# A change to a kernel

A Trainium2 kernel in raw Bass. Each change is traced through the code before it is run; then its result is given, and at the end why.

## The inputs

From the reference program:

~~~python
D_MODEL = 1024
BATCH = 1
SEQ = 512
DEPTH = 2
N_A_LAYERS = DEPTH // 2
N_B_LAYERS = DEPTH - N_A_LAYERS
CONV_WIDTH = 3
D_FF = 2816
N_HEADS = 8
QK_NOPE_DIM = 128
QK_ROPE_DIM = 64
V_HEAD_DIM = 128
Q_LORA_RANK = 512
KV_LORA_RANK = 256
ROPE_THETA = 10000.0
RMS_EPS = 1e-6
Q_BLOCK = 128
DEPTH_2 = 1
HEAD_DIM = 64
A_GROUPS = 4
A_WIDTH = A_GROUPS * HEAD_DIM
CHUNK = 128
B_HEADS = 6
B_WIDTH = B_HEADS * HEAD_DIM
DIL_PAIRS = ((128, 1), (512, 4), (2048, 16))
C_HEADS_PER_GROUP = 2
C_GROUPS = len(DIL_PAIRS)
C_HEADS = C_GROUPS * C_HEADS_PER_GROUP
C_WIDTH = C_HEADS * HEAD_DIM
C_DILATIONS = tuple(d for (w, d) in DIL_PAIRS for _ in range(C_HEADS_PER_GROUP))
N_OFFSETS = DIL_PAIRS[0][0] // DIL_PAIRS[0][1] + 1
MIX_WIDTH = A_WIDTH + B_WIDTH + C_WIDTH
IN_WIDTH = 2 * A_WIDTH + 3 * B_WIDTH + 3 * C_WIDTH
EPS = 1e-6
N_MOD = 6
_drawn_inputs = setup_inputs
def setup_inputs(seed=0):
    out = dict(first_inputs(seed))
    for name, value in second_inputs(seed + 1).items():
        if name != "x":
            out[name + "_2"] = value
    return out
def setup_inputs(seed=0):
    import zlib
    import numpy as np
    out = dict(_drawn_inputs(seed))
    spreads = {}
    factors = {'b_mix_norm': 8.0,
     'b_q_norm': 8.0,
     'kv_in_norm': 8.0,
     'kv_norm': 8.0,
     'ffn_norm': 2.939,
     'g_sgu_2': 5.374,
     'conv_b_2': 4.281,
     'b_sp_2': 2.811}
    for name, (base, spread) in spreads.items():
        noise = np.random.default_rng([zlib.crc32(name.encode()), seed]).standard_normal(out[name].shape)
        drawn = base * np.exp(spread * noise) if base else spread * noise
        out[name] = __import__('jax').numpy.asarray(drawn.astype(out[name].dtype))
    for name, factor in factors.items():
        out[name] = (out[name] * factor).astype(out[name].dtype)
    return out
~~~

## The kernel

This version passes the check below. Parts that the changes do not touch are left out, as marked.

~~~python
from contextlib import ExitStack
import numpy as np
import concourse.bass as bass
from concourse import mybir
F32 = mybir.dt.float32
F32R = mybir.dt.float32r
I32 = mybir.dt.int32
BF16 = mybir.dt.bfloat16
ACT = mybir.ActivationFunctionType
ALU = mybir.AluOpType
AX_X = mybir.AxisListType.X
P = 128
D = 1024
KD = D // P
S = 512
D_FF = 2816
FF = D_FF // P
HEADS = 8
NOPE, ROPE, VD = 128, 64, 128
Q_LORA, KV_LORA = 512, 256
KQ, KKV = Q_LORA // P, KV_LORA // P
# ... lines 22 to 24 left out
HD = 64
A_W, B_W, C_W = 256, 384, 384
GROUPS = A_W // HD
B_HEADS = B_W // HD
# ... lines 29 to 74 left out
def build(nc, w_tiles, ada_tiles, c_in, x_in, vec_in, const_in, rope_in, mask1_in, mask2_in, gsgu_in, wsp_in, pos_in, out):
    T0, M0, DONE_T, DONE_M = schedule()
# ... lines 77 to 80 left out
    with ctx:
        def sb(name, shape, dt=F32, stack=ctx):
            return stack.enter_context(nc.sbuf_tensor(name, shape, dt))
        def sem(name):
            return ctx.enter_context(nc.semaphore(name))
        X = sb("X", [P, KD, S])
        XH = sb("XH", [P, KD, S], F32R)
        XL = sb("XL", [P, KD, S], F32R)
# ... lines 89 to 93 left out
        cos_t = sb("cos_t", [P, S])
        sin_t = sb("sin_t", [P, S])
        rb = sb("rb", [P, S])
        rbl = sb("rbl", [P, S])
        acc = sb("acc", [P, S])
        SQ = sb("SQ", [P, 2, S])
        AT = sb("AT", [P, 2, S])
        RA = sb("RA", [P, S])
        RB = sb("RB", [P, S])
# ... lines 103 to 105 left out
        epsc = sb("epsc", [P, 1])
        gsgu = sb("gsgu", [P, A_W])
# ... lines 108 to 115 left out
        HH = sb("HH", [P, FF, S], F32R, st)
        HL = sb("HL", [P, FF, S], F32R, st)
# ... lines 118 to 123 left out
        QXH = sb("QXH", [P, KD, S], F32R, st)
        QXL = sb("QXL", [P, KD, S], F32R, st)
# ... lines 126 to 128 left out
        VT = sb("VT", [P, HEADS, S], F32, st)
# ... lines 130 to 133 left out
        st2 = ExitStack()
        CL = sb("CL", [P, KKV, S], F32, st2)
        CLH = sb("CLH", [P, KKV, S], F32R, st2)
        CLL = sb("CLL", [P, KKV, S], F32R, st2)
        QL = sb("QL", [P, KQ, S], F32, st2)
# ... lines 139 to 144 left out
        BV = sb("BV", [P, 4, B_W], F32, st)
        CV0 = sb("CV0", [P, 4, P], F32, st)
        CV12 = sb("CV12", [P, 4, 2 * P], F32, st)
        WS = sb("WS", [P, GROUPS, P], F32, st)
        MK1 = sb("MK1", [P, 4, S], F32, st)
        MK2 = sb("MK2", [P, 2 * P], F32, st)
        posi = sb("posi", [P, S], I32, st)
        st2 = ExitStack()
        U = sb("U", [P, 4, A_W], F32, st2)
        VV = sb("VV", [P, 4, A_W], F32, st2)
        VN = sb("VN", [P, 4, A_W], F32, st2)
        YA = sb("YA", [P, 4, A_W], F32, st2)
# ... lines 157 to 170 stand in the diff
        st.close()
# ... lines 172 to 177 stand in the diff
        s_lo = sem("s_lo")
        s_pe = sem("s_pe")
        s_ev = sem("s_ev")
        s_ada_in = [sem(f"s_ada_in{i}") for i in range(2)]
        s_ada = sem("s_ada")
        s_cact = sem("s_cact")
        s_set = sem("s_set")
        s_x = sem("s_x")
# ... lines 186 to 195 left out
        s_nb = sem("s_nb")
# ... lines 197 to 207 left out
        s_auxev = sem("s_auxev")
        s_lh = sem("s_lh")
        s_ll = sem("s_ll")
        s_qk = sem("s_qk")
# ... lines 212 to 222 left out
        s_ws = sem("s_ws")
        s_arg = sem("s_arg")
        s_trig = sem("s_trig")
        s_gelu = sem("s_gelu")
        s_vs = sem("s_vs")
        s_vr = sem("s_vr")
        s_vn = sem("s_vn")
        s_mixed = sem("s_mixed")
        s_ya = sem("s_ya")
        s_y2h = sem("s_y2h")
        s_y2l = sem("s_y2l")
        s_z = sem("s_z")
        s_zb = sem("s_zb")
        s_ln = sem("s_ln")
        s_sp = sem("s_sp")
        s_r = sem("s_r")
        s_wa = sem("s_wa")
        s_w = sem("s_w")
        s_bo = sem("s_bo")
# ... lines 242 to 247 stand in the diff
        s_co = sem("s_co")
        s_fin = sem("s_fin")
        s_out = sem("s_out")
        block = ctx.enter_context(nc.Block())
        def vcol(name, i):
            first = V[name][0]
            return vec[:, first + i:first + i + 1] if isinstance(i, int) else vec[:, bass.ds(i + first, 1)]
        def cc(name):
            return cst[:, C[name][0]:C[name][0] + C[name][1]]
        def at(t, i):
            return t[:, i, :] if isinstance(i, int) else t[:, bass.ds(i, 1), :].rearrange("p a b -> p (a b)")
        def f32(ap):
            return ap.bitcast(F32)
        ADA_AT = ((0, 1), (2,), (3, 4), (5,))
        NORM_CHUNKS = [KD, KD, KD, KKV, KQ, KD, KD, KD, KD]
        N_A, N_F0, N_KV, N_LK, N_LQ, N_F1, N_FIN, N_F2, N_END = range(9)
        SQ0 = [sum(NORM_CHUNKS[:i]) for i in range(10)]
        E_A, E_F0, E_KV, E_Q, E_F1, E_M2, E_F2 = range(7)
# ... lines 266 to 268 left out
        N_TOK = 2 * (A_W // P) + C_W // P + B_W // P
        AUX_YA = AUX_2 + N_TOK + 2 * (C_W // P)
        BLOCKS_A = 4 * HEADS
        BLOCKS_B = 4 * B_HEADS
        class Chain:
# ... lines 274 to 285 left out
            def link(self, ins):
                self.step(ins)
                self.wait()
# ... lines 289 to 342 left out
            def before(i):
                for k in range(RAW):
                    lo(i * RAW + k, k)
# ... lines 346 to 356 left out
        def _(act):
# ... lines 358 to 477 left out
            for a in range(BLOCKS_A + 1):
                if a < BLOCKS_A:
                    L = (a % 4 + 1) * P
# ... lines 481 to 483 left out
                    nc.scalar.activation(PB[a % 4][:, 0:L], ps[SB[a % 4]][:, 0:L], ACT.Exp,
                                         bias=stat[:, 1, a:a + 1], scale=MLA_SCALE,
                                         accum_out=stat[:, 2, a:a + 1]).then_inc(s_p, 1)
                b = a - 1
                if b >= 0:
                    L = (b % 4 + 1) * P
                    act.wait_ge(s_rs, b + 1)
                    nc.scalar.activation(PB[b % 4][:, 0:L], PB[b % 4][:, 0:L], ACT.Copy,
                                         scale=stat[:, 3, b:b + 1]).then_inc(s_pn, 1)
# ... lines 493 to 499 left out
            act.dma_start(MK1[:, :, :], mask1_in).then_inc(s_in["mask"], 16)
            act.dma_start(MK2[:, :], mask2_in).then_inc(s_in["mask"], 16)
            act.dma_start(WS[:, :, :], wsp_in).then_inc(s_in["wsp"], 16)
            act.dma_start(posi[:, :], pos_in).then_inc(s_in["pos"], 16)
            act.wait_ge(s_ms, 1)
            nc.scalar.activation(rb[:, :], rb[:, :], ACT.Sqrt).then_inc(s_root, 1)
            nc.scalar.activation(acc[:, :], acc[:, :], ACT.Sqrt, bias=epsc[:, :], scale=1.0 / D).then_inc(s_root, 1)
            def modulated(nb0, shift):
                for m in range(KD):
                    act.wait_ge(s_nb, nb0 + m + 1)
                    nc.scalar.activation(XH[:, m, :], AT[:, m % 2, :], ACT.Identity,
                                         bias=mod[:, shift * KD + m:shift * KD + m + 1]).then_inc(s_xh, 1)
            modulated(NB_M2, 0)
            act.wait_ge(s_arg, 1)
            nc.scalar.activation(sin_t[:, :], RA[:, :], ACT.Sin, scale=vcol("sin_sign", 0)).then_inc(s_trig, 1)
            act.wait_ge(s_arg, 2)
            nc.scalar.activation(cos_t[:, :], RB[:, :], ACT.Sin).then_inc(s_trig, 1)
            for k in range(22):
                ahead(T0["IN2"] + k)
                if k == 6:
# ... lines 520 to 528 stand in the diff
            nc.scalar.preload_act_table_set("natural_log_exp_and_others")
            def weight(b):
                N = (b % 4 + 1) * P
# ... lines 532 to 566 stand in the diff
            modulated(NB_F2, 3)
            up(2, "UP2", True)
            residual("DN2", 3, None, N_END)
            root(N_END, D, rb)
        @block.vector
        def _(dve):
            ch = Chain(dve, s_dve)
            v = nc.vector
            v.memset(epsc[:, :], EPS).then_inc(s_set, 1)
# ... lines 576 to 583 left out
            def inverse(n, dst):
                dve.wait_ge(s_root, n + 1 + (n > N_FIN))
                v.reciprocal(dst[:, :], dst[:, :]).then_inc(s_rb, 1)
                dve.wait_ge(s_rb, n + 1)
                ch.link(v.memset(acc[:, :], 0.0))
            def lo_half(dst_h, dst_l, src, g, done_h, sem_l):
                dve.wait_ge(*done_h)
                v.scalar_tensor_tensor(dst_l, src, g, f32(dst_h), ALU.mult, ALU.subtract).then_inc(sem_l, 1)
            def product(M, i=0, per=0):
                dve.wait_ge(s_pe, i * per + DONE_M[M])
            def residual(phase, tiles_per_m, e, gname, n, gate=None, beside=None, second=False):
                per = 4 * tiles_per_m
                def body(i):
                    for k in range(4):
# ... lines 598 to 600 left out
                        if gate is None:
                            ins = v.tensor_tensor(at(X, m), bank, at(X, m), ALU.add)
                        else:
                            g = gm[:, gate, m:m + 1] if isinstance(m, int) else \
                                gm[:, gate, :][:, bass.ds(m, 1)]
                            ins = v.scalar_tensor_tensor(at(X, m), bank, g, at(X, m), ALU.mult, ALU.add)
# ... lines 607 to 621 left out
            def up(f, phase, deferred):
                w = f"ffn_conv{f}"
                zero_pads()
                def body(i):
                    for j in range(2):
                        jj = i * 2 + j
                        for half, (pad, dst) in enumerate(((TG, CG), (TU, CU))):
                            M = M0[phase] + 2 * j + half
# ... lines 630 to 705 left out
            def to_aux(aux, M, scale=None, by=None):
# ... lines 707 to 709 left out
                if by is not None:
                    ins = v.tensor_tensor(AT[:, aux % 2, :], ps[M % 4][:, :], by[:, :], ALU.mult)
# ... lines 712 to 732 left out
            for k in range(KKV):
                product(M0["DKV"] + k)
                v.tensor_tensor(CL[:, k, :], ps[(M0["DKV"] + k) % 4][:, :], rb[:, :], ALU.mult).then_inc(s_ev, 1)
                add_square(N_LK, k, k)
            to_aux(AUX_KR, M0["DKV"] + KKV, by=rb)
            inverse(N_LK, rbl)
            for m in range(KKV):
                v.tensor_tensor(CL[:, m, :], CL[:, m, :], rbl[:, :], ALU.mult).then_inc(s_nb, 1)
            for m in range(KKV):
                lo_half(CLH[:, m, :], CLL[:, m, :], CL[:, m, :], vcol("kv_norm", m), (s_lh, m + 1), s_ll)
            dve.wait_ge(s_in["rope"], 32)
            rope(AUX_KR, KR[:, :])
            for k in range(KQ):
# ... lines 746 to 756 stand in the diff
                    product(M)
                    v.tensor_copy(KN[:, h, :], ps[M % 4][:, :]).then_inc(s_ev, 1)
# ... lines 759 to 764 stand in the diff
                v.tensor_copy(QN[:, h, :], ps[M % 4][:, :]).then_inc(s_ev, 1)
                if h < 2:
                    take(AUX_V + HEADS - 2 + h, VT[:, HEADS - 2 + h, :])
            for p in range(HEADS // 2):
                to_aux(AUX_QR + p, M0["UQ"] + HEADS + p)
                if p >= 1:
                    rope(AUX_QR + p - 1, QR[:, p - 1, :])
            rope(AUX_QR + HEADS // 2 - 1, QR[:, HEADS // 2 - 1, :])
            dve.wait_ge(s_in["const"], 16)
            v.tensor_copy(mask16[:, 0, :], cc("ident")).then_inc(s_m16, 1)
            v.tensor_copy(mask16[:, 1, :], cc("causal_neg")).then_inc(s_m16, 1)
            def head_lo(h):
                dve.wait_ge(s_oh, h + 1)
                v.tensor_tensor(OL[:, h, :], ps[h % 2][:, :], f32(OH[:, h, :]), ALU.subtract).then_inc(s_ol, 1)
            for a in range(BLOCKS_A + 3):
                if a < BLOCKS_A:
                    L = (a % 4 + 1) * P
# ... lines 782 to 786 left out
                if 0 <= b:
                    L = (b % 4 + 1) * P
# ... lines 789 to 812 left out
            v.tensor_tensor(rbl[:, :], rbl[:, :], rb[:, :], ALU.mult).then_inc(s_rb, 1)
            dve.wait_ge(s_rb, N_FIN + 1)
            def modulated(e, nb0, row, shift, r):
                for m in range(KD + 1):
                    if m < KD:
                        if m >= 2:
                            dve.wait_ge(s_xl, KD * e + m - 1)
                        v.scalar_tensor_tensor(AT[:, m % 2, :], X[:, m, :], gm[:, row, m:m + 1], r[:, :],
                                               ALU.mult, ALU.mult).then_inc(s_nb, 1)
                    if m >= 1:
                        k = m - 1
                        dve.wait_ge(s_xh, KD * e + k + 1)
                        v.scalar_tensor_tensor(XL[:, k, :], AT[:, k % 2, :],
# ... lines 826 to 845 stand in the diff
                ch.link(v.scalar_tensor_tensor(dst[:, :], acc[:, :], -part1, rbl[:, :], ALU.mult, ALU.add))
                ch.link(v.scalar_tensor_tensor(dst[:, :], acc[:, :], -part2, dst[:, :], ALU.mult, ALU.add))
# ... lines 848 to 854 stand in the diff
                    to_aux(aux, M)
                elif k < N_TOK + 3:
                    to_aux(aux, M, scale=QK_SCALE)
                elif k < N_TOK + 6:
                    to_aux(aux, M)
                else:
                    product(M)
                    v.tensor_scalar(FT[:, k - N_TOK, :], ps[M % 4][:, :], QK_SCALE if k < N_TOK + 9 else 1.0, None,
                                    ALU.mult).then_inc(s_ev, 1)
            def blocks(bank):
                return bank[:, :].rearrange("p (n f) -> p n f", n=4)
            def in_take(k):
                aux = AUX_2 + k
                if k < 2:
                    take(aux, VV[:, :, k * P:(k + 1) * P], blocks)
                elif k < 4:
                    take(aux, U[:, :, (k - 2) * P:(k - 1) * P], blocks)
                elif k == 4:
                    take(aux, CV0[:, :, :], blocks)
                elif k < 7:
                    take(aux, CV12[:, :, (k - 5) * P:(k - 4) * P], blocks)
                elif k < 10:
                    take(aux, BV[:, :, (k - 7) * P:(k - 6) * P], blocks)
                elif k < 16:
# ... lines 879 to 941 stand in the diff
                v.tensor_tensor(XL[:, 5:8, r::4], ps[6 + r % 2][:, 0:3 * P].rearrange("p (c q) -> p c q", c=3),
                                f32(XH[:, 5:8, r::4]), ALU.subtract).then_inc(s_y2l, 1)
            for u in range(8 + 2):
# ... lines 945 to 950 stand in the diff
                    v.tensor_scalar(cstat[:, 1, u:u + 1], cstat[:, 0, u:u + 1], -1.0, None, ALU.mult)\
                        .then_inc(s_cm, 1)
# ... lines 953 to 968 stand in the diff
            modulated(E_F2, NB_F2, 1, 3, rb)
            up(2, "UP2", False)
            residual("DN2", 3, None, None, N_END, gate=3)
            inverse(N_END, rb)
            for m in range(KD):
                v.scalar_tensor_tensor(X[:, m, :], X[:, m, :], vcol("g_final", m), rb[:, :], ALU.mult, ALU.mult)\
                    .then_inc(s_fin, 1)
        @block.tensor
        def _(pe):
            mm = nc.tensor.matmul
            def tile_ready(t, i=0, per=0):
                pe.wait_ge(s_lo, i * per + (t + 1))
            def bank_free(M, i=0, per=0):
                if M >= 4:
                    pe.wait_ge(s_ev, i * per + (M - 3))
                elif not isinstance(i, int) or i > 0:
                    pe.wait_ge(s_ev, i * per + (M - 3))
            def dot(bank, t, blk, xh, xl, first, last):
                h = WH[t % SPL][:, blk * P:(blk + 1) * P]
                lo = WL[t % SPL][:, blk * P:(blk + 1) * P]
                mm(bank, h, xh, start=first, stop=False)
                mm(bank, h, xl, start=False, stop=False)
                return mm(bank, lo, xh, start=False, stop=last)
            def wide(t, M, i=0, per=0, before=None, src=(XH, XL)):
                tile_ready(t, i, per)
                bank_free(M, i, per)
                for k in range(KD):
                    if before:
# ... lines 997 to 1002 stand in the diff
                pe.wait_ge(s_acc, SQ0[n + 1])
# ... lines 1004 to 1014 stand in the diff
                    wide(T0["A_B"] + k, M0["A_B"] + k, i, 4)
            repeat(pe, 2, a_b)
            def out_product(phase, src, ready):
                def body(i):
                    for k in range(4):
                        wide(T0[phase] + k, M0[phase] + k, i, 4, ready if k == 0 else None, src)
                repeat(pe, KD // 4, body)
            out_product("A_OUT", (MH, ML), lambda k: pe.wait_ge(s_yl, k + 1))
# ... lines 1023 to 1032 stand in the diff
                    for k in range(4):
                        M = M0[phase] + k
                        bank_free(M, i, 4)
                        for j in range(3):
                            t = T0[phase] + 3 * k + j
                            tile_ready(t, i, 12)
                            n = min(BLK, FF - BLK * j)
                            pe.wait_ge(s_hl, FF * f + BLK * j + n)
                            for b in range(n):
                                c = BLK * j + b
                                last = dot(ps[M % 4][:, :], t, b, HH[:, c, :], HL[:, c, :], c == 0, c == FF - 1)
                            last.then_inc(s_pe, 1)
# ... lines 1045 to 1047 left out
            def swap(aux, M):
                pe.wait_ge(s_ev, M + 1)
                if aux >= 2:
                    pe.wait_ge(s_auxev, aux - 1)
                mm(ps[5 + aux % 2][:, :], cc("swap"), AT[:, aux % 2, :], start=True, stop=True).then_inc(s_aux, 1)
            def turn(aux, M, strided=False):
                pe.wait_ge(s_ev, M + 1)
                if aux >= 2:
                    pe.wait_ge(s_auxev, aux - 1)
                for n in range(4):
# ... lines 1058 to 1070 stand in the diff
                tile_ready(T0["UKV"] + t)
                for j in range(4):
                    M = M0["UKV"] + 4 * t + j
                    bank_free(M)
                    for k in range(KKV):
                        if t == 0 and j == 0:
                            pe.wait_ge(s_ll, k + 1)
                        last = dot(ps[M % 4][:, :], T0["UKV"] + t, 2 * j + k, CLH[:, k, :], CLL[:, k, :],
                                   k == 0, k == KKV - 1)
                    last.then_inc(s_pe, 1)
# ... lines 1081 to 1085 left out
            for t in range(6):
                tile_ready(T0["UQ"] + t)
                for j in range(2):
                    M = M0["UQ"] + 2 * t + j
                    bank_free(M)
                    for k in range(KQ):
                        if t == 0 and j == 0:
                            pe.wait_ge(s_ll, KKV + k + 1)
                        last = dot(ps[M % 4][:, :], T0["UQ"] + t, KQ * j + k, XH[:, k, :], XL[:, k, :],
# ... lines 1095 to 1105 left out
            for a in range(BLOCKS_A + 4):
                if a < BLOCKS_A:
                    h, qb = a // 4, a % 4
                    L, half = (qb + 1) * P, h % 2 * HD
# ... lines 1110 to 1113 left out
                    mm(bank[:, L - P:L], mask16[:, 0, :], mask16[:, 1, :], start=False, stop=False,
                       skip_group_check=True)
# ... lines 1116 to 1118 left out
                if 0 <= b < BLOCKS_A:
# ... lines 1120 to 1122 left out
                    for kb in range(b % 4 + 1):
                        last = nc.tensor.transpose(ps[6 + b % 2][:, kb * P:(kb + 1) * P],
# ... lines 1125 to 1127 left out
                if 0 <= b:
# ... lines 1129 to 1132 left out
                    for kb in range(qb + 1):
                        last = mm(ps[h % 2][:, qb * P:(qb + 1) * P], VT[:, h, kb * P:(kb + 1) * P],
                                  AT[:, b % 2, kb * P:(kb + 1) * P], start=kb == 0, stop=kb == qb)
                    last.then_inc(s_pv, 1)
            pe.wait_ge(s_ol, HEADS)
# ... lines 1138 to 1140 left out
            sum_squares(N_FIN)
            pe.wait_ge(s_acc2, KD + 2)
            mm(ps[5][:, :], cc("ones"), rbl[:, :], start=True, stop=True).then_inc(s_ssum, 1)
            n_in = 22
            def second_trip(k):
                aux, M = AUX_2 + k, M0["IN2"] + k
                if k < N_TOK:
# ... lines 1148 to 1172 stand in the diff
                    if b >= 2:
# ... lines 1174 to 1203 stand in the diff
                        pe.wait_ge(s_cm, u - 1)
                    mm(ps[u % 2][:, :], FT[half:half + HD, 0, r::4], FT[half:half + HD, 3, :], start=True, stop=True)
                    for g in (1, 2):
# ... lines 1207 to 1227 stand in the diff
                           start=kb == 0, stop=kb == 3)
                    for g in (1, 2):
                        last = mm(dst[half:half + HD, g * P:(g + 1) * P],
                                  CV12[:, r, (g - 1) * P + half:(g - 1) * P + half + HD],
                                  PCT[b % 2][:, (3 + g) * P:(4 + g) * P], start=True, stop=True)
                    last.then_inc(s_co, 1)
            pe.wait_ge(s_y2l, 9)
# ... lines 1235 to 1267 left out
def kernel(**inputs):
# ... lines 1269 to 1271 left out
    const, rope, mask1, mask2, inv2, sign = constants()
# ... lines 1273 to 1334 left out
~~~

## The check

Each version is built for the chip and then run in the instruction-level simulator with its race detector on. The run must end, and the outputs must be finite and agree with the reference within bounds. A version can fail by a data race, a semaphore race, a deadlock, NaN or inf, wrong values, a read of memory that it has not written, or a refusal by the build. The simulator fills memory that was never written with NaN and refuses most reads of bytes that still belong to an earlier tile.

## Change 1, to the kernel above

~~~diff
--- before.py
+++ after.py
@@ -157,14 +157,14 @@
         vst = sb("vst", [P, 3, 4 * GROUPS], F32, st2)
         st2.close()
         st2 = ExitStack()
-        ZB = [sb(f"ZB{i}", [P, S], F32, st2) for i in range(2)]
+        ZB = [sb(f"ZB{i}", [P, S], F32, st2) for i in range(4)]
         EB = [sb(f"EB{i}", [P, S], F32, st2) for i in range(2)]
-        SP = sb("SP", [P, 4, S], F32, st2)
+        SP = sb("SP", [P, 8, S], F32, st2)
         WT = [sb(f"WT{i}", [P, S], F32, st2) for i in range(2)]
         st2.close()
         st2 = ExitStack()
         ZC = [sb(f"ZC{i}", [P, S + 2 * P], F32, st2) for i in range(2)]
-        PC = [sb(f"PC{i}", [P, S + 2 * P], F32, st2) for i in range(2)]
+        PC = [sb(f"PC{i}", [P, S + 2 * P], F32, st2) for i in range(3)]
         PCT = [sb(f"PCT{i}", [P, S + 2 * P], F32, st2) for i in range(2)]
         cstat = sb("cstat", [P, 4, 8], F32, st2)
         st2.close()
@@ -172,6 +172,7 @@
         PB = [SQ[:, 0, :], SQ[:, 1, :], RA[:, :], RB[:, :]]
         SB = (4, 5, 2, 3)
         ps = [ctx.enter_context(nc.psum_tensor(f"ps{i}", [P, S], F32)) for i in range(8)]
+        MIXED = (ps[7], ps[4])
         s_in = {n: sem(f"s_in_{n}") for n in ("x0", "x1", "x2", "x3", "c", "vec", "const", "rope", "gsgu", "wsp", "mask", "pos")}
         s_raw = [sem(f"s_raw{i}") for i in range(RAW)]
         s_hi = sem("s_hi")
@@ -242,6 +243,7 @@
         s_cz = sem("s_cz")
         s_cm = sem("s_cm")
         s_cp = sem("s_cp")
+        s_crs = sem("s_crs")
         s_cn = sem("s_cn")
         s_ct = sem("s_ct")
         s_cc = sem("s_cc")
@@ -520,9 +522,10 @@
                     act.wait_ge(s_auxev, AUX_2 + 4)
                     nc.scalar.activation(VV[:, :, :], VV[:, :, :], ACT.Gelu_apprx_tanh).then_inc(s_gelu, 1)
                     nc.scalar.activation(U[:, :, :], U[:, :, :], ACT.Gelu_apprx_tanh).then_inc(s_gelu, 1)
-            act.wait_ge(s_vs, 1)
-            nc.scalar.activation(vst[:, 1, :], vst[:, 0, :], ACT.Sqrt, bias=epsc[:, :], scale=1.0 / HD)\
-                .then_inc(s_vr, 1)
+                if k == 8:
+                    act.wait_ge(s_vs, 1)
+                    nc.scalar.activation(vst[:, 1, :], vst[:, 0, :], ACT.Sqrt, bias=epsc[:, :], scale=1.0 / HD)\
+                        .then_inc(s_vr, 1)
             for c in range(A_W // P):
                 act.wait_ge(s_aux, AUX_YA + c + 1)
                 nc.scalar.activation(XH[:, c, :], ps[5 + (AUX_YA + c) % 2][:, :], ACT.Copy).then_inc(s_y2h, 1)
@@ -532,35 +535,44 @@
                 if b >= 2:
                     act.wait_ge(s_bo, b - 1)
                 act.wait_ge(s_wa, b + 1)
-                nc.scalar.activation(WT[b % 2][:, 0:N], ZB[b % 2][:, 0:N], ACT.Exp).then_inc(s_w, 1)
+                nc.scalar.activation(WT[b % 2][:, 0:N], ZB[b % 4][:, 0:N], ACT.Exp).then_inc(s_w, 1)
             def pair_hi(c):
                 act.wait_ge(s_bo, 8 * c + 8)
-                nc.scalar.activation(XH[:, 2 + c, :], ps[6 + c % 2][:, :], ACT.Copy).then_inc(s_y2h, 1)
-            for b in range(BLOCKS_B):
-                N = (b % 4 + 1) * P
-                act.wait_ge(s_zb, b + 1)
-                E = EB[b % 2][:, 0:N]
-                ch.link(nc.scalar.activation(E, ZB[b % 2][:, 0:N], ACT.Abs))
-                ch.link(nc.scalar.activation(E, E, ACT.Exp, scale=-1.0))
-                nc.scalar.activation(E, E, ACT.Ln, bias=1.0).then_inc(s_ln, 1)
-                if b >= 1:
-                    weight(b - 1)
-                if b % 8 == 2 and b > 8:
+                nc.scalar.activation(XH[:, 2 + c, :], ps[7 - c % 2][:, :], ACT.Copy).then_inc(s_y2h, 1)
+            for b in range(BLOCKS_B + 3):
+                if b < BLOCKS_B:
+                    N = (b % 4 + 1) * P
+                    if b >= 2:
+                        act.wait_ge(s_sp, b - 1)
+                    act.wait_ge(s_zb, b + 1)
+                    E = EB[b % 2][:, 0:N]
+                    ch.link(nc.scalar.activation(E, ZB[b % 4][:, 0:N], ACT.Abs))
+                    ch.link(nc.scalar.activation(E, E, ACT.Exp, scale=-1.0))
+                    nc.scalar.activation(E, E, ACT.Ln, bias=1.0).then_inc(s_ln, 1)
+                if b >= 3:
+                    weight(b - 3)
+                if b % 8 == 4 and b > 8:
                     pair_hi(b // 8 - 1)
-            weight(BLOCKS_B - 1)
             pair_hi(B_HEADS // 2 - 1)
             def class_hi(r):
                 act.wait_ge(s_co, 2 * r + 2)
                 nc.scalar.activation(XH[:, 5:8, r::4], ps[6 + r % 2][:, 0:3 * P].rearrange("p (c q) -> p c q", c=3),
                                      ACT.Copy).then_inc(s_y2h, 1)
-            for u in range(8):
-                if u >= 2:
-                    act.wait_ge(s_ct, u - 1)
-                act.wait_ge(s_cm, u + 1)
-                nc.scalar.activation(PC[u % 2][:, :], ZC[u % 2][:, :], ACT.Exp, bias=cstat[:, 1, u:u + 1],
-                                     accum_out=cstat[:, 2, u:u + 1]).then_inc(s_cp, 1)
-                if u % 2 == 1 and u > 1:
-                    class_hi(u // 2 - 1)
+            for u in range(9):
+                if u < 8:
+                    if u >= 3:
+                        act.wait_ge(s_ct, u - 2)
+                    act.wait_ge(s_cm, u + 1)
+                    nc.scalar.activation(PC[u % 3][:, :], ZC[u % 2][:, :], ACT.Exp, bias=cstat[:, 1, u:u + 1],
+                                         accum_out=cstat[:, 2, u:u + 1]).then_inc(s_cp, 1)
+                b = u - 1
+                if b >= 0:
+                    act.wait_ge(s_crs, b + 1)
+                    nc.scalar.activation(PC[b % 3][:, :], PC[b % 3][:, :], ACT.Copy, scale=cstat[:, 3, b:b + 1])\
+                        .then_inc(s_cn, 1)
+                if u % 2 == 1 and u >= 5:
+                    class_hi((u - 5) // 2)
+            class_hi(2)
             class_hi(3)
             residual("OUT2", 1, None, N_F2)
             root(N_F2, D, rb)
@@ -746,11 +758,6 @@
                 product(M0["DQ"] + k)
                 v.tensor_tensor(QL[:, k, :], ps[(M0["DQ"] + k) % 4][:, :], rb[:, :], ALU.mult).then_inc(s_ev, 1)
                 add_square(N_LQ, k, k)
-            inverse(N_LQ, rbl)
-            for m in range(KQ):
-                v.tensor_tensor(QL[:, m, :], QL[:, m, :], rbl[:, :], ALU.mult).then_inc(s_nb, 1)
-            for m in range(KQ):
-                lo_half(XH[:, m, :], XL[:, m, :], QL[:, m, :], vcol("q_norm", m), (s_lh, KKV + m + 1), s_ll)
             for t in range(HEADS // 2):
                 for g in range(2):
                     h, M = 2 * t + g, M0["UKV"] + 4 * t + 2 * g
@@ -759,6 +766,13 @@
                     if t > 0:
                         take(AUX_V + h - 2, VT[:, h - 2, :])
                     to_aux(AUX_V + h, M + 1)
+                if t == 0:
+                    inverse(N_LQ, rbl)
+                    for m in range(KQ):
+                        v.tensor_tensor(QL[:, m, :], QL[:, m, :], rbl[:, :], ALU.mult).then_inc(s_nb, 1)
+                if t == 1:
+                    for m in range(KQ):
+                        lo_half(XH[:, m, :], XL[:, m, :], QL[:, m, :], vcol("q_norm", m), (s_lh, KKV + m + 1), s_ll)
             for h in range(HEADS):
                 M = M0["UQ"] + h
                 product(M)
@@ -826,20 +840,20 @@
                                                mod[:, shift * KD + k:shift * KD + k + 1], f32(XH[:, k, :]),
                                                ALU.add, ALU.subtract).then_inc(s_xl, 1)
             modulated(E_M2, NB_M2, 0, 0, rbl)
-            for m in range(KD):
+            def first_result(m):
                 v.scalar_tensor_tensor(X[:, m, :], X[:, m, :], vcol("final", m), rb[:, :], ALU.mult, ALU.mult)\
                     .then_inc(s_x, 1)
-            dve.wait_ge(s_x, KD)
-            dve.wait_ge(s_in["pos"], 16)
-            ch.link(v.tensor_copy(rbl[:, :], posi[:, :]))
-            ch.link(v.tensor_scalar(rbl[:, :], rbl[:, :], vcol("inv_freq", 0), None, ALU.mult))
             two_pi = 2.0 * np.pi
             part1 = 6.28125
             part2 = 507.0 / 2 ** 18
             part3 = two_pi - part1 - part2
             magic = 1.5 * 2 ** 23
             limit = 3.1415925
-            for dst, quarter in ((RA, 0.0), (RB, 0.25)):
+            def positions():
+                dve.wait_ge(s_in["pos"], 16)
+                ch.link(v.tensor_copy(rbl[:, :], posi[:, :]))
+                ch.link(v.tensor_scalar(rbl[:, :], rbl[:, :], vcol("inv_freq", 0), None, ALU.mult))
+            def angle(dst, quarter):
                 ch.link(v.tensor_scalar(acc[:, :], rbl[:, :], 1.0 / two_pi, quarter, ALU.mult, ALU.add))
                 ch.link(v.tensor_scalar(acc[:, :], acc[:, :], magic, None, ALU.add))
                 ch.link(v.tensor_scalar(acc[:, :], acc[:, :], -magic, None, ALU.add))
@@ -848,7 +862,6 @@
                 ch.link(v.scalar_tensor_tensor(dst[:, :], acc[:, :], -part3, dst[:, :], ALU.mult, ALU.add))
                 ch.link(v.tensor_scalar(dst[:, :], dst[:, :], quarter * two_pi, limit, ALU.add, ALU.min))
                 v.tensor_scalar(dst[:, :], dst[:, :], -limit, None, ALU.max).then_inc(s_arg, 1)
-            ch.link(v.memset(acc[:, :], 0.0))
             def in_tile(k):
                 M, aux = M0["IN2"] + k, AUX_2 + k
                 if k < N_TOK:
@@ -879,63 +892,87 @@
                     if k == 10:
                         dve.wait_ge(s_trig, 2)
                     rope(aux, FT[:, k - N_TOK, :])
+            def by_group(t):
+                return t.rearrange("p n (g c) -> p (n g) c", g=GROUPS)
+            def v_squares():
+                dve.wait_ge(s_gelu, 1)
+                ch.link(v.tensor_tensor(VN[:, :, :], VV[:, :, :], VV[:, :, :], ALU.mult))
+                v.reduce_sum(vst[:, 0, :], by_group(VN[:, :, :]), AX_X).then_inc(s_vs, 1)
+            def v_norm():
+                dve.wait_ge(s_vr, 1)
+                ch.link(v.reciprocal(vst[:, 2, :], vst[:, 1, :]))
+                ch.link(v.tensor_tensor(by_group(VN[:, :, :]), by_group(VV[:, :, :]),
+                                        vst[:, 2, :].unsqueeze(2).to_broadcast([P, 4 * GROUPS, HD]), ALU.mult))
+                dve.wait_ge(s_in["gsgu"], 16)
+                v.tensor_tensor(VN[:, :, :], VN[:, :, :], gsgu[:, :].unsqueeze(1).to_broadcast([P, 4, A_W]),
+                                ALU.mult).then_inc(s_vn, 1)
+            def gating():
+                dve.wait_ge(s_mixed, 1)
+                dve.wait_ge(s_gelu, 2)
+                for g in range(GROUPS):
+                    last = v.scalar_tensor_tensor(
+                        YA[:, :, g * HD:(g + 1) * HD],
+                        MIXED[g // 2][:, (g % 2) * 256:(g % 2) * 256 + 256].rearrange("p (n c) -> p n c", n=4),
+                        vcol("b_sp", g), U[:, :, g * HD:(g + 1) * HD], ALU.add, ALU.mult)
+                last.then_inc(s_ya, 1)
             for k in range(22):
                 in_tile(k)
                 if k >= 1:
                     in_take(k - 1)
-            def by_group(t):
-                return t.rearrange("p n (g c) -> p (n g) c", g=GROUPS)
-            dve.wait_ge(s_gelu, 1)
-            ch.link(v.tensor_tensor(VN[:, :, :], VV[:, :, :], VV[:, :, :], ALU.mult))
-            v.reduce_sum(vst[:, 0, :], by_group(VN[:, :, :]), AX_X).then_inc(s_vs, 1)
-            dve.wait_ge(s_vr, 1)
-            ch.link(v.reciprocal(vst[:, 2, :], vst[:, 1, :]))
-            ch.link(v.tensor_tensor(by_group(VN[:, :, :]), by_group(VV[:, :, :]),
-                                    vst[:, 2, :].unsqueeze(2).to_broadcast([P, 4 * GROUPS, HD]), ALU.mult))
-            dve.wait_ge(s_in["gsgu"], 16)
-            v.tensor_tensor(VN[:, :, :], VN[:, :, :], gsgu[:, :].unsqueeze(1).to_broadcast([P, 4, A_W]), ALU.mult)\
-                .then_inc(s_vn, 1)
-            dve.wait_ge(s_mixed, 1)
-            dve.wait_ge(s_gelu, 2)
-            for g in range(GROUPS):
-                last = v.scalar_tensor_tensor(
-                    YA[:, :, g * HD:(g + 1) * HD],
-                    ps[g // 2][:, (g % 2) * 256:(g % 2) * 256 + 256].rearrange("p (n c) -> p n c", n=4),
-                    vcol("b_sp", g), U[:, :, g * HD:(g + 1) * HD], ALU.add, ALU.mult)
-            last.then_inc(s_ya, 1)
+                if k < KD:
+                    first_result(k)
+                if k == 3:
+                    positions()
+                    angle(RA, 0.0)
+                if k == 5:
+                    angle(RB, 0.25)
+                    ch.link(v.memset(acc[:, :], 0.0))
+                if k == 7:
+                    v_squares()
+                if k == 9:
+                    v_norm()
+                if k == 12:
+                    gating()
             for c in range(A_W // P):
                 dve.wait_ge(s_y2h, c + 1)
                 v.tensor_tensor(XL[:, c, :], ps[5 + (AUX_YA + c) % 2][:, :], f32(XH[:, c, :]), ALU.subtract)\
                     .then_inc(s_y2l, 1)
+            def logits(b):
+                N = (b % 4 + 1) * P
+                dve.wait_ge(s_z, b + 1)
+                if b >= 4:
+                    dve.wait_ge(s_w, b - 3)
+                v.tensor_copy(ZB[b % 4][:, 0:N], ps[b % 2][:, 0:N]).then_inc(s_zb, 1)
+            def softplus(b):
+                h, kb, N = b // 4, 3 - b % 4, (b % 4 + 1) * P
+                sp = SP[:, h % 2 * 4 + kb, :]
+                dve.wait_ge(s_ln, b + 1)
+                if h >= 2:
+                    dve.wait_ge(s_r, 4 * (h - 1))
+                ch.link(v.scalar_tensor_tensor(sp[:, kb * P:S], ZB[b % 4][:, 0:N], 0.0, EB[b % 2][:, 0:N],
+                                               ALU.max, ALU.add))
+                v.tensor_tensor(sp[:, kb * P:kb * P + P], sp[:, kb * P:kb * P + P], cc("strict"), ALU.mult)\
+                    .then_inc(s_sp, 1)
             def exponent(b):
                 N = (b % 4 + 1) * P
-                Z = ZB[b % 2]
+                Z = ZB[b % 4]
                 dve.wait_ge(s_r, b + 1)
                 ch.link(v.tensor_tensor(Z[:, 0:N], Z[:, 0:N], ps[2 + b % 2][:, 0:N], ALU.subtract))
                 v.tensor_tensor(Z[:, 0:P], Z[:, 0:P], cc("strict_neg"), ALU.add).then_inc(s_wa, 1)
-            for b in range(BLOCKS_B):
-                kb, N = 3 - b % 4, (b % 4 + 1) * P
-                dve.wait_ge(s_z, b + 1)
-                if b >= 2:
-                    dve.wait_ge(s_w, b - 1)
-                v.tensor_copy(ZB[b % 2][:, 0:N], ps[b % 2][:, 0:N]).then_inc(s_zb, 1)
-                if b >= 1:
-                    exponent(b - 1)
-                dve.wait_ge(s_ln, b + 1)
-                ch.link(v.scalar_tensor_tensor(SP[:, kb, kb * P:S], ZB[b % 2][:, 0:N], 0.0, EB[b % 2][:, 0:N],
-                                               ALU.max, ALU.add))
-                v.tensor_tensor(SP[:, kb, kb * P:kb * P + P], SP[:, kb, kb * P:kb * P + P], cc("strict"), ALU.mult)\
-                    .then_inc(s_sp, 1)
-                if b % 8 == 3 and b > 8:
-                    pair_lo = b // 8 - 1
-                    dve.wait_ge(s_y2h, 2 + pair_lo + 1)
-                    v.tensor_tensor(XL[:, 2 + pair_lo, :], ps[6 + pair_lo % 2][:, :], f32(XH[:, 2 + pair_lo, :]),
-                                    ALU.subtract).then_inc(s_y2l, 1)
-            exponent(BLOCKS_B - 1)
-            c = B_HEADS // 2 - 1
-            dve.wait_ge(s_y2h, 2 + c + 1)
-            v.tensor_tensor(XL[:, 2 + c, :], ps[6 + c % 2][:, :], f32(XH[:, 2 + c, :]), ALU.subtract)\
-                .then_inc(s_y2l, 1)
+            def pair_lo(c):
+                dve.wait_ge(s_y2h, 2 + c + 1)
+                v.tensor_tensor(XL[:, 2 + c, :], ps[7 - c % 2][:, :], f32(XH[:, 2 + c, :]), ALU.subtract)\
+                    .then_inc(s_y2l, 1)
+            for b in range(BLOCKS_B + 3):
+                if b < BLOCKS_B:
+                    logits(b)
+                if 0 <= b - 1 < BLOCKS_B:
+                    softplus(b - 1)
+                if b >= 3:
+                    exponent(b - 3)
+                if b % 8 == 5 and b > 8:
+                    pair_lo(b // 8 - 1)
+            pair_lo(B_HEADS // 2 - 1)
             dve.wait_ge(s_in["mask"], 32)
             def class_lo(r):
                 dve.wait_ge(s_y2h, 5 + r + 1)
@@ -945,6 +982,8 @@
                 if u < 8:
                     r = u // 2
                     dve.wait_ge(s_cz, u + 1)
+                    if u >= 2:
+                        dve.wait_ge(s_cp, u - 1)
                     ch.step(v.tensor_tensor(ZC[u % 2][:, 0:S], ps[u % 2][:, :], MK1[:, r, :], ALU.add))
                     ch.link(v.tensor_tensor(ZC[u % 2][:, S:S + 2 * P], ps[2 + u % 2][:, 0:2 * P], MK2[:, :], ALU.add))
                     ch.link(v.reduce_max(cstat[:, 0, u:u + 1], ZC[u % 2][:, :], AX_X))
@@ -953,16 +992,17 @@
                 b = u - 1
                 if 0 <= b < 8:
                     dve.wait_ge(s_cp, b + 1)
-                    ch.link(v.reciprocal(cstat[:, 3, b:b + 1], cstat[:, 2, b:b + 1]))
-                    v.tensor_scalar(PC[b % 2][:, :], PC[b % 2][:, :], cstat[:, 3, b:b + 1], None, ALU.mult)\
-                        .then_inc(s_cn, 1)
+                    v.reciprocal(cstat[:, 3, b:b + 1], cstat[:, 2, b:b + 1]).then_inc(s_crs, 1)
+                b = u - 2
+                if 0 <= b:
                     dve.wait_ge(s_ct, b + 1)
                     if b >= 2:
                         dve.wait_ge(s_co, b - 1)
                     ch.step(v.tensor_copy(PCT[b % 2][:, 0:S], ps[4][:, :]))
                     v.tensor_copy(PCT[b % 2][:, S:S + 2 * P], ps[5][:, 0:2 * P]).then_inc(s_cc, 1)
-                if u % 2 == 0 and u >= 4:
-                    class_lo(u // 2 - 2)
+                if u % 2 == 0 and u >= 6:
+                    class_lo((u - 6) // 2)
+            class_lo(2)
             class_lo(3)
             residual("OUT2", 1, None, None, N_F2, gate=2)
             inverse(N_F2, rb)
@@ -997,6 +1037,17 @@
                         before(k)
                     last = dot(ps[M % 4][:, :], t, k, src[0][:, k, :], src[1][:, k, :], k == 0, k == KD - 1)
                 last.then_inc(s_pe, 1)
+            def pair(t, M, before, src=(XH, XL)):
+                for j in range(2):
+                    tile_ready(t + j)
+                    bank_free(M + j)
+                for k in range(KD):
+                    before(k)
+                    for j in range(2):
+                        last = dot(ps[(M + j) % 4][:, :], t + j, k, src[0][:, k, :], src[1][:, k, :], k == 0,
+                                   k == KD - 1)
+                        if k == KD - 1:
+                            last.then_inc(s_pe, 1)
             def inputs(e):
                 return lambda k: pe.wait_ge(s_xl, KD * e + k + 1)
             def sum_squares(n):
@@ -1004,11 +1055,12 @@
                 mm(ps[4][:, :], cc("ones"), acc[:, :], start=True, stop=True).then_inc(s_ssum, 1)
             def a_ch(i):
                 start = isinstance(i, int)
-                for k in range(4):
-                    wide(T0["A_CH"] + k, M0["A_CH"] + k, i, 4, inputs(E_A) if start and k == 0 else None)
-                    if start and k == 0:
-                        pe.wait_ge(s_in["const"], 16)
-                        sum_squares(N_A)
+                if start:
+                    pair(T0["A_CH"], M0["A_CH"], inputs(E_A))
+                    pe.wait_ge(s_in["const"], 16)
+                    sum_squares(N_A)
+                for k in range(2 * start, 4):
+                    wide(T0["A_CH"] + k, M0["A_CH"] + k, i, 4)
             repeat(pe, 4, a_ch, peel=1)
             def a_b(i):
                 for k in range(4):
@@ -1023,10 +1075,12 @@
             def up(f, phase, e, n):
                 def body(i):
                     start = isinstance(i, int)
-                    for k in range(4):
-                        wide(T0[phase] + k, M0[phase] + k, i, 4, inputs(e) if start and k == 0 else None)
-                        if start and k == 0 and n is not None:
+                    if start:
+                        pair(T0[phase], M0[phase], inputs(e))
+                        if n is not None:
                             sum_squares(n)
+                    for k in range(2 * start, 4):
+                        wide(T0[phase] + k, M0[phase] + k, i, 4)
                 repeat(pe, FF // 2, body, peel=1)
             def down(f, phase):
                 def body(i):
@@ -1058,13 +1112,14 @@
                     src = AT[:, aux % 2, n::4] if strided else AT[:, aux % 2, n * P:(n + 1) * P]
                     last = nc.tensor.transpose(ps[5 + aux % 2][:, n * P:(n + 1) * P], src, cc("ident"))
                 last.then_inc(s_aux, 1)
-            for k in range(3):
-                wide(T0["DKV"] + k, M0["DKV"] + k, before=inputs(E_KV) if k == 0 else None)
-                if k == 0:
-                    sum_squares(N_KV)
-            for k in range(KQ):
-                wide(T0["DQ"] + k, M0["DQ"] + k, before=inputs(E_Q) if k == 0 else None, src=(QXH, QXL))
-                if k == 0:
+            pair(T0["DKV"], M0["DKV"], inputs(E_KV))
+            sum_squares(N_KV)
+            wide(T0["DKV"] + 2, M0["DKV"] + 2)
+            pair(T0["DQ"], M0["DQ"], inputs(E_Q), src=(QXH, QXL))
+            for k in range(1, KQ):
+                if k > 1:
+                    wide(T0["DQ"] + k, M0["DQ"] + k, src=(QXH, QXL))
+                if k == 1:
                     sum_squares(N_LK)
                     swap(AUX_KR, M0["DKV"] + 2)
             for t in range(HEADS // 2):
@@ -1148,25 +1203,29 @@
                     turn(aux, M, strided=k in (5, 6))
                 elif k < N_TOK + 6:
                     swap(aux, M)
-            for k in range(n_in):
-                wide(T0["IN2"] + k, M0["IN2"] + k, before=inputs(E_M2) if k == 0 else None)
-                if k >= 1:
-                    second_trip(k - 1)
-            pe.wait_ge(s_ws, 1)
-            pe.wait_ge(s_vn, 1)
-            for g in range(GROUPS):
-                last = mm(ps[g // 2][:, (g % 2) * 256:(g % 2) * 256 + 256].rearrange("p (n c) -> p n c", n=4),
-                          WS[:, g, :], VN[:, :, g * HD:(g + 1) * HD], start=True, stop=True)
-            last.then_inc(s_mixed, 1)
+            pair(T0["IN2"], M0["IN2"], inputs(E_M2))
+            for k in range(1, n_in):
+                if k > 1:
+                    wide(T0["IN2"] + k, M0["IN2"] + k)
+                second_trip(k - 1)
+                if k == 10:
+                    pe.wait_ge(s_ws, 1)
+                    pe.wait_ge(s_vn, 1)
+                    for g in range(GROUPS):
+                        last = mm(MIXED[g // 2][:, (g % 2) * 256:(g % 2) * 256 + 256]
+                                  .rearrange("p (n c) -> p n c", n=4),
+                                  WS[:, g, :], VN[:, :, g * HD:(g + 1) * HD], start=True, stop=True)
+                    last.then_inc(s_mixed, 1)
             pe.wait_ge(s_ya, 1)
             for c in range(A_W // P):
                 aux = AUX_YA + c
+                pe.wait_ge(s_auxev, aux - 1 if c == 0 else AUX_YA)
                 for n in range(4):
                     last = nc.tensor.transpose(ps[5 + aux % 2][:, n * P:(n + 1) * P], YA[:, n, c * P:(c + 1) * P],
                                                cc("ident"))
                 last.then_inc(s_aux, 1)
-            pe.wait_ge(s_y2l, A_W // P)
-            for b in range(BLOCKS_B + 2):
+            pe.wait_ge(s_ev, M0["IN2"] + n_in)
+            for b in range(BLOCKS_B + 4):
                 if b < BLOCKS_B:
                     h, kb = b // 4, 3 - b % 4
                     N, half = S - kb * P, h % 2 * HD
@@ -1174,30 +1233,32 @@
                         pe.wait_ge(s_zb, b - 1)
                     mm(ps[b % 2][:, 0:N], FT[half:half + HD, 9 + h // 2, kb * P:(kb + 1) * P],
                        FT[half:half + HD, 6 + h // 2, kb * P:S], start=True, stop=True).then_inc(s_z, 1)
-                c = b - 1
+                c = b - 2
                 if 0 <= c < BLOCKS_B:
-                    kb = 3 - c % 4
+                    h, kb = c // 4, 3 - c % 4
                     N = S - kb * P
                     pe.wait_ge(s_sp, c + 1)
                     if c >= 2:
                         pe.wait_ge(s_wa, c - 1)
-                    last = mm(ps[2 + c % 2][:, 0:N], cc("tri"), SP[:, kb, kb * P:S], start=True, stop=True)
+                    last = mm(ps[2 + c % 2][:, 0:N], cc("tri"), SP[:, h % 2 * 4 + kb, kb * P:S], start=True, stop=True)
                     for later in range(kb + 1, 4):
-                        last = mm(ps[2 + c % 2][:, (later - kb) * P:N], cc("ones"), SP[:, later, later * P:S],
-                                  start=False, stop=True, skip_group_check=True)
+                        last = mm(ps[2 + c % 2][:, (later - kb) * P:N], cc("ones"),
+                                  SP[:, h % 2 * 4 + later, later * P:S], start=False, stop=True,
+                                  skip_group_check=True)
                     last.then_inc(s_r, 1)
-                c = b - 2
+                c = b - 4
                 if 0 <= c:
                     h, kb = c // 4, 3 - c % 4
                     half = h % 2 * HD
                     pe.wait_ge(s_w, c + 1)
-                    if h == 4 and kb == 3:
-                        pe.wait_ge(s_y2l, 3)
-                    mm(ps[6 + h // 2 % 2][half:half + HD, kb * P:S], BV[:, kb, h * HD:(h + 1) * HD],
+                    if kb == 3 and h in (2, 4):
+                        pe.wait_ge(s_y2l, 2 if h == 2 else 3)
+                    mm(ps[7 - h // 2 % 2][half:half + HD, kb * P:S], BV[:, kb, h * HD:(h + 1) * HD],
                        WT[c % 2][:, 0:S - kb * P], start=kb == 3, stop=True, skip_group_check=True)\
                         .then_inc(s_bo, 1)
-            pe.wait_ge(s_y2l, 5)
-            for u in range(8 + 2):
+            pe.wait_ge(s_qk, 1 + HEADS // 2 + 2 * (C_W // P))
+            pe.wait_ge(s_wa, BLOCKS_B)
+            for u in range(8 + 3):
                 if u < 8:
                     r, half = u // 2, u % 2 * HD
                     if u >= 2:
@@ -1207,21 +1268,21 @@
                         last = mm(ps[2 + u % 2][:, (g - 1) * P:g * P], FT[half:half + HD, g, r::4],
                                   FT[half:half + HD, 3 + g, r::4], start=True, stop=True)
                     last.then_inc(s_cz, 1)
-                b = u - 1
+                b = u - 2
                 if 0 <= b < 8:
                     pe.wait_ge(s_cn, b + 1)
                     if b >= 1:
                         pe.wait_ge(s_cc, b)
                     for n in range(6):
                         last = nc.tensor.transpose(ps[4 + n // 4][:, n % 4 * P:(n % 4 + 1) * P],
-                                                   PC[b % 2][:, n * P:(n + 1) * P], cc("ident"))
+                                                   PC[b % 3][:, n * P:(n + 1) * P], cc("ident"))
                     last.then_inc(s_ct, 1)
-                b = u - 2
+                b = u - 3
                 if 0 <= b:
                     r, half = b // 2, b % 2 * HD
                     pe.wait_ge(s_cc, b + 1)
-                    if r >= 2 and b % 2 == 0:
-                        pe.wait_ge(s_y2l, 5 + r - 1)
+                    if b % 2 == 0:
+                        pe.wait_ge(s_y2l, 4 + r)
                     dst = ps[6 + r % 2]
                     for kb in range(4):
                         mm(dst[half:half + HD, 0:P], CV0[:, kb, half:half + HD], PCT[b % 2][:, kb * P:(kb + 1) * P],
~~~

### Trace

**1. Diff in order.**
- Buffers: ZB goes 2→4, SP goes 4→8 planes, PC goes 2→3. `MIXED = (ps[7], ps[4])` and `s_crs` are new.
- ACT: the sqrt of `vst` moves into the IN2 loop at k == 8. The B loop becomes 27 trips with `weight(b - 3)`. Pair banks become `7 - c % 2`. The C loop normalises PC on ACT.
- DVE: `inverse(N_LQ)` moves after UKV t = 0 and its lo halves after t = 1. `first_result`, `positions`, `angle`, `v_squares`, `v_norm` and `gating` move inside the 22-trip IN2 loop. B and C are skewed.
- PE: `pair` interleaves two tiles. The mixing matmuls move to IN2 k == 10. New waits on `s_auxev`, `s_ev`, `s_qk` and `s_wa`. B and C are skewed.

**2. Overlay sizes.** B scratch is 8 + 4 + 16 + 4 = 32 KiB, against 20 before. C scratch is 6 + 9 + 6 = 21 KiB. The printed B/C tiles under them (BV 6, CV0 2, CV12 4, WS 2, MK1 8, MK2 1, posi 2) are small beside the 88 KiB of HH and HL in another stack. The total cannot be formed, and no overflow is indicated.

**3. Do the overlays clash?** ZB0..3 lie over U and VV, EB over VN, SP over YA and vst. The first `logits` waits for `s_z`, which PE issues after `pe.wait_ge(s_ya, 1)`. SP planes 0 and 1 come after both `s_y2l` steps, which follow the YA transposes through `s_aux` and `s_y2h`. In C, ZC is written after `s_cz`, which follows PE's `s_w` 24 and `s_wa` 24. Ordered.

**4. MIXED banks.** IN2 uses ps[0..3] for products and ps[5], ps[6] for aux. ps[4] and ps[7] carry nothing else there. `s_vn` comes from DVE after the earlier reads of those banks. Pair 0 reuses ps[7] only after `s_ya`. Each `start=True` clears bits only, and no group here accumulates. Sound.

**5. Aux transposes of YA.** N_TOK = 10, so AUX_YA = AUX_2 + 16. c = 0 waits for AUX_YA - 1, which frees the bank of AUX_YA - 2. c = 1 waits for AUX_YA. Both are right.

**6. B loop.**
- b = 4: DVE `logits(4)` needs `s_w` 1, from ACT b = 3, after `s_wa` 1 from DVE b = 3, after `s_r` 1 from PE b = 2, after `s_sp` 1 from DVE b = 1.
- Middle: at PE b = 20, c = 16 and h = 4 needs `s_y2l` 3, given by `pair_lo(0)` at DVE b = 13, after `pair_hi(0)` at ACT b = 12, needing `s_bo` 8 from PE b = 11.
- Last: ACT b = 26 runs `weight(23)`, whose `s_bo` 22 comes from PE b = 25.
- SP reuse: h = 2 waits for `s_r` 4, all four blocks of head 0.

No cycle and no early overwrite.

**7. C loop.** ACT u = 3 rewrites PC[0] after `s_ct` 1. DVE u = 2 rewrites ZC[0] after `s_cp` 1. PE b = 4 needs `s_y2l` 6 from DVE u = 6, whose `class_lo(0)` needs `class_hi(0)` at ACT u = 5 and `s_co` 2 from PE u = 4. PE b = 6 at u = 9 needs 7 from DVE u = 8. The in-place Copy waits for `s_crs`, which follows `s_cp`. The loop ends.

**8. IN2 statistics chain.** `v_squares` at DVE k = 7 needs the gelu at ACT k = 6, which needs `s_auxev` AUX_2 + 4, given by `in_take(3)` at DVE k = 4. ACT k = 8 then serves `v_norm` at DVE k = 9. PE k = 10 mixes and DVE k = 12 gates. Here ACT has already called `ahead` for the tiles involved, so this chain closes.

**9. The angles: can ACT still feed the weights?** The ACT lines around them do not change:
`act.wait_ge(s_arg, 1)` … `act.wait_ge(s_arg, 2)` … then `for k in range(22): ahead(T0["IN2"] + k)`.
Before the change, DVE raised `s_arg` twice before any `in_tile`. Now `angle(RA, 0.0)` comes after `in_tile(3)` and `angle(RB, 0.25)` after `in_tile(5)`. `in_tile(5)` needs the product of IN2 tile 5, and PE needs `tile_ready` for it through `s_lo`. ACT's queue is in order, so no `ahead` of the loop runs until tile 5 has been multiplied.

**10. How far ahead could ACT have got?** The body of `ahead` is left out. It is called once per weight tile, and the split halves live in `WH[t % SPL]` and `WL[t % SPL]`, so it reads as the high-half split. Tile 0 of IN2 cannot finish until XL[7] exists. That needs ACT's `modulated(NB_M2, 0)`, which stands immediately before the waits. So any splits ACT made for tiles 0 to 5 would have to be resident together before `modulated` ended, which takes SPL of at least 6.

**11. Is there room for six slots?** `dot` indexes up to eight 128-wide blocks, so a slot is about 4 KiB for WH and 4 KiB for WL in fp32, or 48 KiB for six. The main printed permanent tiles are X, XH, XL at 48, five S-wide tiles at 10, SQ and AT at 8, RA and RB at 4, giving 70 KiB. Other stacks have QXH, QXL 32, VT 16, CL, CLH, CLL 12 and QL 8. KN and QN, indexed by eight heads, would add about 32, and QR and KR about 10. These do not all stand at once, but HH and HL alone, at 88, bring the permanent tiles to near 158 KiB before any weights. Six slots give about 206, and the `raw` tiles, four of 4 KiB, take that over the about 208 KiB per partition that the Trainium skill states as usable in SBUF. A lead of two tiles is what fits.

**12. Following it to the stop.** With such a lead PE finishes the first few IN2 tiles and then waits on `s_lo`. DVE waits in `product` for a tile no later than 5, before raising `s_arg` 2 (possibly before 1). ACT waits on `s_arg` and never splits the next tile. The three wait in a ring on every schedule.

**13. MLA move, briefly.** DVE now needs UKV tile 0's products before raising `s_nb` for QL. The order of ACT's `ahead` calls there is left out, so nothing is concluded.

**14. Weighing.** The B, C and MIXED rewrites hold up. The certain-looking fault is the ring ACT (`s_arg`) → DVE (`product`) → PE (`s_lo`) → ACT (`ahead`), resting on the unseen body of `ahead` and backed by the space bound. The forecast is a hang early in IN2.

Verdict before the run: it deadlocks (chance of passing: 17 in 100).

### Result

The version deadlocked.

~~~text
DeadlockException: Deadlock detected!
simulate(): machine quiescent with 8 timeline(s) still parked — deadlock:
  Core 0: PL waits for ACT, ACT waits for DVE, DVE waits for PE, PE waits for PL.
  The program has branches, so an instruction said to be still to come may never run.
  Core 0: PL is stuck at I-265 (TensorTensor, kernel.py:342): s_hi (Sem116) is 195 and must be >= 196. ACT I-1513 (Activation, kernel.py:372) would add 1, but comes 3 instructions after I-1508, where ACT is stuck; 51 more instructions would add to it.
  Core 0: ACT is stuck at I-1508 (Activation, kernel.py:516): s_arg (Sem164) is 0 and must be >= 1. DVE I-4047 (TensorScalarPtr, kernel.py:864) would add 1, but comes 17 instructions after I-4017, where DVE is stuck; 1 more instruction would add to it.
  Core 0: DVE is stuck at I-4017 (EventSemaphore, just before kernel.py:727): s_pe (Sem118) is 213 and must be >= 214. PE I-7860 (Matmult, kernel.py:1031) would add 1, but comes 24 instructions after I-7836, where PE is stuck; 43 more instructions would add to it.
  Core 0: PE is stuck at I-7836 (EventSemaphore, just before kernel.py:1029): s_lo (Sem117) is 195 and must be >= 196. PL I-253 (TensorTensor, kernel.py:342) adds 1 on each pass of its loop, and PL is stuck in that loop at I-265; 10 more instructions would add to it.
  Core 0: SP is stuck at I-9544 (FusedRegOps, just before kernel.py:312): s_lo (Sem117) is 195 and must be >= 196. PL I-253 (TensorTensor, kernel.py:342) adds 1 on each pass of its loop,
~~~

## Trying a fix

Step 9 found it: ACT stands at `act.wait_ge(s_arg, 1)` with `s_arg` 0, DVE needs `s_pe` 214, PE needs `s_lo` 196, PL needs `s_hi` 196, and ACT's next split comes after its wait. The repair takes both sine steps inside ACT's loop. The SP line is cut.

~~~diff
--- before.py
+++ after.py
@@ -513,10 +513,11 @@
                                          bias=mod[:, shift * KD + m:shift * KD + m + 1]).then_inc(s_xh, 1)
             modulated(NB_M2, 0)
-            act.wait_ge(s_arg, 1)
-            nc.scalar.activation(sin_t[:, :], RA[:, :], ACT.Sin, scale=vcol("sin_sign", 0)).then_inc(s_trig, 1)
-            act.wait_ge(s_arg, 2)
-            nc.scalar.activation(cos_t[:, :], RB[:, :], ACT.Sin).then_inc(s_trig, 1)
             for k in range(22):
                 ahead(T0["IN2"] + k)
+                if k == 4:
+                    act.wait_ge(s_arg, 1)
+                    nc.scalar.activation(sin_t[:, :], RA[:, :], ACT.Sin, scale=vcol("sin_sign", 0)).then_inc(s_trig, 1)
+                    act.wait_ge(s_arg, 2)
+                    nc.scalar.activation(cos_t[:, :], RB[:, :], ACT.Sin).then_inc(s_trig, 1)
                 if k == 6:
                     act.wait_ge(s_auxev, AUX_2 + 4)
~~~

PE has passed `pair`, so the split missing is tile 2 or later, and the loop's first `ahead` likely supplies it. At k == 4 the splits then reach tile 6, while `s_arg` 2 needs only tile 5. `s_trig` 2 is first needed at DVE trip 11, and the gelu at k == 6 and the root at k == 8 keep their order. The skewed loops have not yet run, so a hidden race there is the main risk. Chance of passing: 80 in 100.

The patched version passed the check.

The run confirms that the ring is gone and that the B, C and `MIXED` rewrites pass in the simulator; the patched version was not run on a chip. The patch cures the fault and keeps the change's work inside the IN2 loop. At k == 4 ACT still waits until `angle(RB, 0.25)`, which DVE runs after `in_tile(5)`, is done, so later splits wait for it. "The splits then reach tile 6" guesses at the unseen `ahead`.

## Why change 1 failed

Each engine runs its own instruction stream and meets the others only through semaphores, as the Trainium skill's architecture overview states. In these streams a wait holds back the work that the code places behind it. A wait may therefore not stand in front of work that its own increment needs. Before the change, both angles were raised ahead of any `in_tile`, so ACT's waits before its loop needed no tile of IN2. By this rule a chip would hang too (not run).

The trace in hindsight. The forecast was right. Step 9 decided it, and step 12 described the ring. Step 12's "The three wait in a ring" and step 14's list omit Pool: the ring has four engines, since PE waits for `s_lo` from Pool, which waits for `s_hi` from ACT. Step 12's "(possibly before 1)" is what happened: `s_arg` was 0.
Step 8's "this chain closes" could hold only once ACT had passed `s_arg`; the patched version leaves that chain's trips as they were, and it ran through.
Steps 10, 11 and 12 rested on the unseen `ahead` and on guessed tile sizes. The message bears out a lead too small for tile 5: DVE is stuck before `s_arg` 1, so at tile 3 or earlier, and PE's next increment is the one that DVE waits for. PE's stuck wait lies 24 instructions before its increment, the length of one `wide`, so `pair` was already behind it.
The passing run bears out steps 3 to 7 in the simulator.

To carry over. When work on one engine moves into a loop fed by another, check every wait that stays before the feeding engine's own loop: its increment must not stand behind a tile which that loop has still to supply.
